# A change to a kernel

A Trainium2 kernel in raw Bass. Each change is traced through the code before it is run; then its result is given, and at the end why.

## The inputs

From the reference program:

~~~python
D_MODEL = 1024
BATCH = 1
SEQ = 256
DEPTH = 2
PLE_DIM = 256
D_FF = 2816
DA_QK_DIM = 64
DA_V_DIM = 2 * DA_QK_DIM
DA_HEADS = (D_MODEL // 2) // DA_V_DIM
DA_WIDTH = DA_HEADS * DA_V_DIM
SSM_GROUP = 16
SSM_WIDTH = D_MODEL // 4
SSM_GROUPS = SSM_WIDTH // SSM_GROUP
SSM_STATE = 64
SA_HEAD_DIM = 64
SA_WIDTH = D_MODEL // 4
SA_HEADS = SA_WIDTH // SA_HEAD_DIM
IDX_HEADS = 8
IDX_DIM = 32
TOPK_MAX = 256
REL_BUCKETS = 32
REL_MAX_DIST = 128
N_ATT_HEADS = DA_HEADS + SA_HEADS
Q_BLOCK = 128
D_MIX = DA_WIDTH + SSM_WIDTH + SA_WIDTH
ALPHA = (2 * DEPTH) ** 0.25
BETA = (8 * DEPTH) ** -0.25
LN_EPS = 1e-5
IN_SIZES = (DA_HEADS * 2 * DA_QK_DIM, DA_HEADS * 2 * DA_QK_DIM, DA_HEADS * DA_V_DIM,
            SSM_WIDTH,
            SA_HEADS * SA_HEAD_DIM, SA_HEAD_DIM, SA_HEAD_DIM,
            IDX_HEADS * IDX_DIM, IDX_DIM, IDX_HEADS)
IN_COLS = sum(IN_SIZES)
kernel_name = "hybrid_diffattn_s5_dsa_macaron_deepnorm"
~~~

The reference program's inputs, by name, type and shape:

~~~text
x: float32 [1, 256, 1024]
p: float32 [2, 1, 256, 256]
rel_bias: float32 [32, 8]
ffn1_w_gate: float32 [2, 1024, 2816]
ffn1_w_up: float32 [2, 1024, 2816]
ffn1_w_down: float32 [2, 2816, 1024]
ln1_g: float32 [2, 1024]
ln1_b: float32 [2, 1024]
w_in: float32 [2, 1024, 2472]
w_o: float32 [2, 1024, 1024]
da_lam_q1: float32 [2, 64]
da_lam_k1: float32 [2, 64]
da_lam_q2: float32 [2, 64]
da_lam_k2: float32 [2, 64]
da_subln_g: float32 [2, 128]
ssm_lam_re: float32 [2, 16, 64]
ssm_lam_im: float32 [2, 16, 64]
ssm_log_dt: float32 [2, 16]
ssm_b_re: float32 [2, 16, 64, 16]
ssm_b_im: float32 [2, 16, 64, 16]
ssm_c_re: float32 [2, 16, 16, 64]
ssm_c_im: float32 [2, 16, 16, 64]
ssm_d: float32 [2, 256]
ssm_w_glu: float32 [2, 256, 256]
ln2_g: float32 [2, 1024]
ln2_b: float32 [2, 1024]
ffn2_w_gate: float32 [2, 1024, 2816]
ffn2_w_up: float32 [2, 1024, 2816]
ffn2_w_down: float32 [2, 2816, 1024]
ple_w_proj: float32 [2, 256, 1024]
ple_w_gate: float32 [2, 1024, 1024]
ln3_g: float32 [2, 1024]
ln3_b: float32 [2, 1024]
~~~

## The kernel

This version passes the check below. Parts that the changes do not touch are left out, as marked.

~~~python
import math
from contextlib import ExitStack
import numpy as np
import concourse.bass as bass
from concourse import mybir
from concourse.alu_op_type import AluOpType as ALU
F32 = mybir.dt.float32
F32R = mybir.dt.float32r
ACT = mybir.ActivationFunctionType
AX = mybir.AxisListType
P = 128
D_MODEL, SEQ, DEPTH = 1024, 256, 2
PLE_DIM, D_FF = 256, 2816
KT = D_MODEL // P
NT = SEQ // P
DA_HEADS, DA_QK, DA_V = 4, 64, 128
SSM_GROUP, SSM_WIDTH, SSM_GROUPS, SSM_STATE = 16, 256, 16, 64
SA_HEADS, SA_DIM = 4, 64
IDX_HEADS, IDX_DIM = 8, 32
TOPK = SEQ // 4
REL_BUCKETS, REL_MAX_DIST = 32, 128
N_ATT = DA_HEADS + SA_HEADS
ALPHA = (2 * DEPTH) ** 0.25
LN_EPS = 1e-5
IN_SIZES = (512, 512, 512, SSM_WIDTH, 256, 64, 64, 256, 32, 8)
IN_COLS = sum(IN_SIZES)
C_Q, C_K, C_V, C_U, C_SQ, C_SK, C_SV, C_IQ, C_IK, C_IW = (sum(IN_SIZES[:i]) for i in range(10))
CHUNK = 256
CHUNKS = D_FF // CHUNK
WIN_GROUPS = 6
WIN_COLS = IN_COLS // WIN_GROUPS
assert CHUNKS * CHUNK == D_FF and WIN_COLS * WIN_GROUPS == IN_COLS and WIN_COLS % 2 == 0
A_FFN1, A_WIN = 0, CHUNKS
A_WO = A_WIN + WIN_GROUPS
A_GATE = A_WO + 2
A_FFN2 = A_GATE + 2
A_GROUPS = A_FFN2 + CHUNKS
B_FFN1, B_PROJ = 0, CHUNKS
B_FFN2 = B_PROJ + 1
B_GROUPS = B_FFN2 + CHUNKS
A_UNITS, B_UNITS = 4, 2
A_ALL, B_ALL = A_GROUPS * A_UNITS, B_GROUPS * B_UNITS
NEG = -1e30
TAKEN = -3e38
STATE_TILES = SSM_GROUPS // 2
UNITS = DA_HEADS * NT
TILE_ORDER = [*range(STATE_TILES // 2, STATE_TILES), *range(STATE_TILES // 2)]
MIX_ROWS = (0, 6, 2, 4)
SA_SCORES, SA_TURN, SA_OUT, SA_SCALE = {1: 1, 5: 0}, {3: 1, 7: 0}, {4: 1, 8: 0}, {5: 1, 9: 0}
BU_LATE, SCAN_LATE, C_LATE = {1: 6, 3: 7}, {0: 4, 2: 5, 4: 6, 6: 7}, {1: 3, 3: 4, 5: 5, 7: 6}
R_DT, R_G1, R_B1, R_G2, R_B2, R_RE, R_IM, R_D, R_SUB, ROWS = 0, 8, 16, 24, 32, 40, 48, 56, 58, 59
Q_G1, Q_B1, Q_G2, Q_B2, Q_MAG, Q_COS, Q_SIN, Q_FRE, Q_FIM, Q_MISC, NQ = range(11)
M_D, M_SUB, M_NLAM = 0, 2, 3
TWO_PI = 2 * math.pi
PI_A = 6.28125
PI_B = float(np.float32(round((TWO_PI - PI_A) * 2 ** 21) / 2 ** 21))
PI_C = float(np.float32(TWO_PI - PI_A - PI_B))
ROUND = 1.5 * 2 ** 23
def lam_init(layer):
    return 0.8 - 0.6 * math.exp(-0.3 * layer)
def bucket_selector():
    n = np.maximum(255 - np.arange(3 * P), 0)
    exact = REL_BUCKETS // 2
    nf = np.maximum(n, 1).astype(np.float32)
    large = exact + (np.log(nf / np.float32(exact)) / np.float32(math.log(REL_MAX_DIST / exact))
                     * np.float32(REL_BUCKETS - exact)).astype(np.int32)
    b = np.where(n < exact, n, np.minimum(large, REL_BUCKETS - 1))
    return (b[None, :] == np.arange(REL_BUCKETS)[:, None]).astype(np.float32)
def build(nc, a):
    ctx = ExitStack()
    with ctx:
        def sb(name, shape, dt=F32):
            return ctx.enter_context(nc.sbuf_tensor(name, shape, dt))
        def sem(name):
            return ctx.enter_context(nc.semaphore(name))
# ... lines 76 to 86 left out
        h = sb("h", [P, NT, CHUNK])
        bias = sb("bias", [P, N_ATT, SEQ])
        causal = sb("causal", [P, SEQ])
        ident = sb("ident", [P, P])
# ... lines 91 to 100 left out
        dt_row = sb("dt_row", [P, 2])
        prmT = sb("prmT", [P, ROWS])
        lp = sb("lp", [P, NQ, 8])
        small = sb("small", [P, 8, 8])
        lams = sb("lams", [P, 2])
        lam_consts = sb("lam_consts", [P, 2, DEPTH])
        stats = sb("stats", [P, NT, 2, 6])
        mv = sb("mv", [P, NT, 2])
        var, rstd = sb("var", [P, NT]), sb("rstd", [P, NT])
        mhalf = sb("mhalf", [P, 8])
        isc = sb("isc", [P, NT, SEQ])
        top8 = sb("top8", [P, NT, 8])
        sel = sb("sel", [P, NT, SEQ])
        wis = sb("wis", [P, NT, IDX_HEADS])
        da_e = sb("da_e", [P, 2, 2, SEQ])
        da_nm = sb("da_nm", [P, 2, 2])
        da_sum, da_r = sb("da_sum", [P, UNITS, 2]), sb("da_r", [P, UNITS, 2])
        aT = sb("aT", [P, 2, SEQ])
        junk = sb("junk", [P, P])
        ss, rms = sb("ss", [P, NT, DA_HEADS]), sb("rms", [P, NT, DA_HEADS])
        sa_nm, sa_sum = sb("sa_nm", [P, NT, SA_HEADS]), sb("sa_sum", [P, NT, SA_HEADS])
# ... lines 122 to 141 left out
        ps = ctx.enter_context(nc.psum_tensor("ps", [P, 8, 512], F32))
        GU, ACC, TR, MISC = 0, 2, 6, 7
        LN_BANKS = (0, 1, 6, 7)
        a_loaded = [sem(f"a_loaded{i}") for i in range(2)]
        b_loaded = [sem(f"b_loaded{i}") for i in range(2)]
        a_hi, a_lo, a_used = sem("a_hi"), sem("a_lo"), sem("a_used")
        b_hi, b_lo, b_used = sem("b_hi"), sem("b_lo"), sem("b_used")
        names = """x_loaded rows_loaded dtrow_loaded lamv_loaded sel_loaded ssm_loaded glu_loaded p_loaded
            gb_loaded gb_used ident_set causal_set dt_expanded rows_turned prm_out table_turned table_out table_stored
            bias_loaded bias_ready dt_exp sin_in sin_out lam_in lam_exp lp_ready
            x_ready turned lnT_scaled lnT_act actT_hi_ready actT_ready p_turned pT_hi_ready pT_ready
            gate_act h_ready h_turned hT_hi_ready hT_ready ffn_done acc_read var_ready rs_ready z_ready
            twiddles b_ready c_ready bc_turned in_out c_out x_updated
            win_done hp_ready kdup_ready ix_turned ix_out qk_turned qk_out ixs_done ixs_read sel_ready
            bu_done bu_out bu_used derot_ready y_ready prod_ready c_done
            das_done das_read da_max da_exp da_a da_turned da_aT da_o da_o_out ss_scaled rms_ready mix_da
            sas_done sas_read sa_max sa_exp sa_turned sa_aT_ready sa_o mix_sa
            y_full gelu_done glu_done glu_act ssm_out mix_turned mixT_hi wo_done
            proj_done gate_done gate_sig ple_done stored""".split()
        s = {n: sem(n) for n in names}
        block = ctx.enter_context(nc.Block())
        def mm3(pe, out, act_hi, act_lo, w_hi, w_lo, first, last):
            pe.matmul(out, act_hi, w_hi, start=first, stop=False)
            pe.matmul(out, act_hi, w_lo, start=False, stop=False)
            return pe.matmul(out, act_lo, w_hi, start=False, stop=last)
        def bc(ap, n):
            return ap.unsqueeze(ap.ndim).broadcast_to([*ap.shape, n])
        def rep(ap, n):
            return ap.unsqueeze(1).broadcast_to([ap.shape[0], n, *ap.shape[1:]])
        @block.sync
        def _(sp):
            def load(dst, src, done):
                return sp.dma_start(dst, src).then_inc(done, 16)
            def load_a(L, n, k, srcs):
                for half in range(2):
                    sp.wait_ge(a_lo, L * A_ALL + n * A_UNITS + (k * A_UNITS + 2 * half + 2))
                    for dst, src in srcs(4 * half):
                        load(dst, src, a_loaded[half])
            def load_b(L, m, k, src):
                for half in range(2):
                    sp.wait_ge(b_lo, L * B_ALL + m * B_UNITS + (k * B_UNITS + half + 1))
                    load(raw_b[:, half, :], src(half), b_loaded[half])
            def ffn(L, gate, up, down, a0, b0, small_loads=None, following=None):
                def gate_up(n, k, col):
                    def srcs(k0):
                        for i, w in enumerate((gate, up)):
                            yield (raw_a[:, k0:k0 + 4, i * CHUNK:(i + 1) * CHUNK],
                                   w[L, k0 * P:(k0 + 4) * P, bass.ds(col, CHUNK)]
                                   .rearrange("(k p) f -> p k f", p=P))
                    load_a(L, n, k, srcs)
                def down_rows(n, k, col):
                    load_b(L, n, k, lambda half: down[L, bass.ds(col + half * P, P), :])
                gate_up(0, a0, 0)
                if small_loads:
                    small_loads()
                with sp.Fori(0, CHUNKS - 1) as c:
                    col = sp.snap(c * CHUNK)
                    gate_up(c, a0 + 1, col + CHUNK)
                    down_rows(c, b0, col)
                if following:
                    following()
                down_rows(0, b0 + CHUNKS - 1, D_FF - CHUNK)
            def wide(w, L, c0, cols, pairs=(0, 2, 4, 6)):
                def srcs(k0):
                    for k in (k0 + 2, k0):
                        r = pairs[k // 2]
                        yield (raw_a[:, k:k + 2, 0:cols],
                               w[L, r * P:(r + 2) * P, c0:c0 + cols].rearrange("(k p) f -> p k f", p=P))
                return srcs
            def load_norm(L, g, b):
                load(gb[:, 0, :], g[bass.ds(L, 1), :].broadcast_to([P, D_MODEL]), s["gb_loaded"])
                load(gb[:, 1, :], b[bass.ds(L, 1), :].broadcast_to([P, D_MODEL]), s["gb_loaded"])
# ... lines 214 to 231 left out
                def load_w_in(i):
                    load_a(L, 0, A_WIN + i, wide(a["w_in"], L, (WIN_GROUPS - 1 - i) * WIN_COLS, WIN_COLS))
# ... lines 234 to 254 left out
        def _(pool):
            TT, MUL, ADD, SUB = pool.tensor_tensor, ALU.mult, ALU.add, ALU.subtract
            def load_setup(dst, src, done):
                pool.dma_start(dst, src).then_inc(done, 16)
# ... lines 259 to 278 left out
            pool.wait_ge(s["table_stored"], 16)
            pool.dma_start(bias[:, :, :], a["table_rows"]).then_inc(s["bias_loaded"], 16)
            pool.wait_ge(s["bias_loaded"], 16)
            TT(bias[:, :, :], bias[:, :, :], rep(causal[:, :], N_ATT), ADD)
            pool.drain().then_inc(s["bias_ready"], 1)
            def power(L, k):
                for t in range(NT):
                    pool.wait_ge(s["var_ready"], L * 6 + 2 * k + t + 1)
                    TT(rstd[:, t:t + 1], var[:, t:t + 1], mhalf[:, 0:1], ALU.pow).then_inc(s["rs_ready"], 1)
            def update_x(L, k):
                pool.wait_ge(s["gb_loaded"], L * 96 + 32 * (k + 1))
                for t in range(NT):
                    pool.wait_ge(s["z_ready"], L * 4 + 2 * k + t + 1)
                    TT(x[:, t, :], z[:, t, :], gb[:, 0, :], MUL)
                pool.drain()
                for t in range(NT):
                    ins = TT(x[:, t, :], x[:, t, :], gb[:, 1, :], ADD)
                pool.drain().then_inc(s["x_updated"], 1)
                pool.sem_inc(s["gb_used"], 1)
            def rms_power(L, pair):
                pool.wait_ge(s["ss_scaled"], L * 2 + pair + 1)
                q = slice(2 * pair, 2 * pair + 2)
                TT(rms[:, :, q], ss[:, :, q], mhalf[:, 0:4].rearrange("p (t h) -> p t h", t=NT),
                   ALU.pow).then_inc(s["rms_ready"], 1)
            with pool.Fori(0, DEPTH) as L:
# ... lines 304 to 306 left out
                pool.wait_ge(s["x_ready"], L * NT + NT)
                for part, (f0, f1, op) in enumerate(((fre, fim, SUB), (fim, fre, ADD))):
                    TT(b_tmp[:, 0, :, :], b_nat[:, 0, :, :], f0, MUL)
                    TT(b_tmp[:, 1, :, :], b_nat[:, 1, :, :], f1, MUL)
# ... lines 311 to 377 left out
        def _(act):
            def hi_unit(L, n, k, p, cols=512):
                act.wait_ge(a_loaded[p // 2], L * (A_GROUPS * 32) + n * 32 + (k + 1) * 32)
                act.wait_ge(a_used, L * A_ALL + n * A_UNITS + (k * A_UNITS + p + 1))
                act.activation(hi_a[:, 2 * p:2 * p + 2, 0:cols], raw_a[:, 2 * p:2 * p + 2, 0:cols], ACT.Copy).then_inc(a_hi, 1)
            def hi_b_unit(L, m, k, u):
                act.wait_ge(b_loaded[u], L * (B_GROUPS * 16) + m * 16 + (k + 1) * 16)
                act.wait_ge(b_used, L * B_ALL + m * B_UNITS + (k * B_UNITS + u + 1))
                act.activation(hi_b[:, u, :], raw_b[:, u, :], ACT.Copy).then_inc(b_hi, 1)
            def evict(bank, dst, turned, count, done, scale=None):
                act.wait_ge(s[turned], count)
                act.activation(dst, bank, ACT.Copy).then_inc(s[done], 1)
            def parameters(L):
                act.wait_ge(s["lam_in"], L + 1)
                act.activation(lams[:, :], lams[:, :], ACT.Exp).then_inc(s["lam_exp"], 1)
                act.wait_ge(s["prm_out"], L + 1)
                act.activation(small[:, 0, :], prmT[:, R_DT:R_DT + 8], ACT.Exp).then_inc(s["dt_exp"], 1)
                act.wait_ge(s["sin_in"], L + 1)
                act.activation(lp[:, Q_MAG, :], lp[:, Q_MAG, :], ACT.Exp)
                act.activation(lp[:, Q_SIN, :], small[:, 1, :], ACT.Sin)
                act.activation(lp[:, Q_COS, :], small[:, 1, :], ACT.Sin, scale=0.5).then_inc(s["sin_out"], 1)
            def ffn(L, a0, b0, f, following):
                base = f * CHUNKS
                def hidden(c, k):
                    act.wait_ge(a_used, L * A_ALL + c * A_UNITS + (A_UNITS + (a0 + k) * A_UNITS + A_UNITS))
                    act.wait_ge(s["h_turned"], L * 2 * CHUNKS + c + (base + k))
                    for t in range(NT):
                        act.activation(h[:, t, :], ps[:, GU + t, 0:CHUNK], ACT.Sigmoid).then_inc(s["gate_act"], 1)
                def hidden_hi(c, k, dst=hT_hi[:, :, :]):
                    act.wait_ge(s["h_turned"], L * 2 * CHUNKS + c + (base + k + 1))
                    act.activation(dst.rearrange("p a t -> p (a t)"), ps[:, TR, :],
                                   ACT.Copy).then_inc(s["hT_hi_ready"], 1)
                for p in range(3):
                    hi_unit(L, 0, a0 + 1, p)
                hidden(0, 0)
                if not f:
                    evict(ps[:, ACC, :], pT_hi[:, :, :].rearrange("p a t -> p (a t)"), "p_turned", L + 1, "pT_hi_ready")
                hi_unit(L, 0, a0 + 1, 3)
                for u in range(2):
                    hi_b_unit(L, 0, b0, u)
                if not f:
                    parameters(L)
                with act.Fori(1, CHUNKS - 1) as c:
                    hi_unit(L, c, a0 + 1, 0)
                    hidden_hi(c, -1)
                    hi_unit(L, c, a0 + 1, 1)
                    hi_unit(L, c, a0 + 1, 2)
                    hidden(c, 0)
                    hi_unit(L, c, a0 + 1, 3)
                    for u in range(2):
                        hi_b_unit(L, c, b0, u)
                c = CHUNKS - 1
                if following:
                    hi_unit(L, 0, a0 + c + 1, 0)
                hidden_hi(0, c - 1)
                if following:
                    hi_unit(L, 0, a0 + c + 1, 1)
                    hi_unit(L, 0, a0 + c + 1, 2)
                hidden(0, c)
                if following:
                    hi_unit(L, 0, a0 + c + 1, 3)
                hidden_hi(0, c, actT_hi[:, 0:2, :])
                for u in range(2):
                    hi_b_unit(L, 0, b0 + c, u)
            def act_hi(L, k, src, sem_in, count, scale=1.0):
                b = k % 4
                act.wait_ge(s[sem_in], count)
                act.activation(actT_hi[:, 2 * b:2 * b + 2, :].rearrange("p k t -> p (k t)"), src,
                               ACT.Copy).then_inc(s["actT_hi_ready"], 1)
            def norm_turned(L, k, g, b):
                def scaled(i):
                    act.wait_ge(s["turned"], L * 12 + 4 * (k + 1) + i + 1)
                    for kk in range(2):
                        c = 2 * i + kk
                        ins = act.activation(lnT[:, c, :], ps[:, LN_BANKS[i], kk * SEQ:(kk + 1) * SEQ], ACT.Identity,
                                             bias=lp[:, b, c:c + 1], scale=lp[:, g, c:c + 1])
                    ins.then_inc(s["lnT_act"], 1)
                for i in range(4):
                    if i < 2:
                        act.wait_ge(s["lnT_scaled"], L * 4 + 2 * k + i + 1)
                    else:
                        act.wait_ge(s["lnT_act"], L * 4 + 2 * k + i - 1)
                    act.activation(actT_hi[:, 2 * i:2 * i + 2, :], lnT[:, 2 * i:2 * i + 2, :],
                                   ACT.Copy).then_inc(s["actT_hi_ready"], 1)
                    if i + 2 < 4:
                        scaled(i + 2)
            with act.Fori(0, DEPTH) as L:
                for p in range(2):
                    hi_unit(L, 0, A_FFN1, p)
                for i in range(4):
                    act.wait_ge(s["turned"], L * 12 + i + 1)
                    act.activation(actT_hi[:, 2 * i:2 * i + 2, :].rearrange("p k t -> p (k t)"),
                                   ps[:, LN_BANKS[i], :], ACT.Copy).then_inc(s["actT_hi_ready"], 1)
                for p in range(2, 4):
                    hi_unit(L, 0, A_FFN1, p)
                ffn(L, A_FFN1, B_FFN1, 0, True)
                act.wait_ge(s["bc_turned"], L * 2 + 1)
                act.activation(inT[:, :, :, :].rearrange("p a r c -> p (a r c)"), ps[:, MISC, :],
                               ACT.Copy).then_inc(s["in_out"], 1)
                act.wait_ge(s["bc_turned"], L * 2 + 2)
                cT = ps[:, TR, :].rearrange("p (r j c) -> p r j c", r=2, c=32)
                for i, (r, sign) in enumerate(((0, 1.0), (0, -1.0), (1, -1.0))):
                    ins = act.activation(outT[:, :, i, :], cT[:, r, :, :], ACT.Copy, scale=sign)
                ins.then_inc(s["c_out"], 1)
                norm_turned(L, 0, Q_G1, Q_B1)
                def copy_out(bank, dst, turned, count, done):
                    act.wait_ge(s[turned], count)
                    act.activation(dst, bank, ACT.Copy).then_inc(s[done], 1)
                def bu_out(n):
                    if n == 0:
                        act.wait_ge(s["x_updated"], L * 2 + 1)
                    if n >= 2:
                        act.wait_ge(s["bu_used"], L * STATE_TILES + n - 1)
                    copy_out(ps[:, 6, :], bu_sb[:, n % 2, :, :].rearrange("p c t -> p (c t)"),
                             "bu_done", L * STATE_TILES + n + 1, "bu_out")
                def qk_out(n):
                    dst = (kT, qT)[n // 2][:, 2 * (n % 2):2 * (n % 2) + 2, :].rearrange("p a t -> p (a t)")
                    copy_out(ps[:, n % 2, :], dst, "qk_turned", L * 4 + n + 1, "qk_out")
# ... lines 496 to 529 left out
                qk_out(3)
                def mix_hi(n, bank, scale=1.0):
                    act.wait_ge(s["mix_turned"], L * 3 + n + 1)
                    act.activation(actT_hi[:, 2 * n:2 * n + 2, :].rearrange("p k t -> p (k t)"), ps[:, bank, :],
                                   ACT.Copy, scale=scale).then_inc(s["mixT_hi"], 1)
                sub = lp[:, Q_MISC, M_SUB:M_SUB + 1]
                for i in range(UNITS + 3):
                    if i < UNITS:
                        N = P * (i % 2 + 1)
# ... lines 539 to 557 left out
                    if i - 1 in SA_SCORES:
                        qb = SA_SCORES[i - 1]
                        N = P * (qb + 1)
                        act.wait_ge(s["sa_max"], L * 2 + (1 - qb) + 1)
                        for hd in range(SA_HEADS):
                            ins = act.activation(sa_e[:, hd, 0:N], sa_e[:, hd, 0:N], ACT.Exp,
                                                 bias=sa_nm[:, qb, hd:hd + 1], accum_out=sa_sum[:, qb, hd:hd + 1])
                        ins.then_inc(s["sa_exp"], 1)
                    if i in SA_TURN:
# ... lines 567 to 575 left out
                mix_hi(2, 0, sub)
                act.wait_ge(s["glu_done"], L + 1)
                act.activation(ysg.rearrange("p a t -> p (a t)"), ps[:, 6, :], ACT.Sigmoid).then_inc(s["glu_act"], 1)
                act.wait_ge(s["ssm_out"], L + 1)
                act.activation(actT_hi[:, 6:8, :], ysg, ACT.Copy).then_inc(s["mixT_hi"], 1)
                for p in range(4):
                    hi_unit(L, 0, A_WO + 1, p)
                for u in range(2):
                    hi_b_unit(L, 0, B_PROJ, u)
                for p in range(4):
                    hi_unit(L, 0, A_GATE, p)
                norm_turned(L, 1, Q_G2, Q_B2)
                for i in range(2):
                    for p in range(4):
                        hi_unit(L, 0, A_GATE + i + 1, p)
                    act.wait_ge(s["gate_done"], L * 2 + i + 1)
                    act.wait_ge(s["x_updated"], L * 2 + 2)
                    for t in range(NT):
                        act.activation(z[:, t, i * 512:(i + 1) * 512], ps[:, (GU, TR)[i] + t, :],
                                       ACT.Sigmoid).then_inc(s["gate_sig"], 1)
                ffn(L, A_FFN2, B_FFN2, 1, False)
        @block.vector
        def _(dve):
            TT, TS, STT = dve.tensor_tensor, dve.tensor_scalar, dve.scalar_tensor_tensor
            MUL, ADD, SUB, MAX = ALU.mult, ALU.add, ALU.subtract, ALU.max
            def flat(t):
                return t.rearrange("p a t -> p (a t)")
            def lo_unit(L, n, k, p, cols=512):
                dve.wait_ge(a_hi, L * A_ALL + n * A_UNITS + (k * A_UNITS + p + 1))
                q = slice(2 * p, 2 * p + 2)
                TT(lo_a[:, q, 0:cols], raw_a[:, q, 0:cols], hi_a[:, q, 0:cols].bitcast(F32), SUB).then_inc(a_lo, 1)
            def lo_b_unit(L, m, k, u):
                dve.wait_ge(b_hi, L * B_ALL + m * B_UNITS + (k * B_UNITS + u + 1))
                TT(lo_b[:, u, :], raw_b[:, u, :], hi_b[:, u, :].bitcast(F32), SUB).then_inc(b_lo, 1)
            re, im = prmT[:, R_RE:R_RE + 8], prmT[:, R_IM:R_IM + 8]
            sm = [small[:, i, :] for i in range(8)]
            def parameters_in(L):
                dve.wait_ge(s["lamv_loaded"], L * 64 + 64)
                for i in range(2):
                    TT(lamv[:, 2 * i, :], lamv[:, 2 * i, :], lamv[:, 2 * i + 1, :], MUL)
                dve.memset(lp[:, Q_MISC, :], 0.0)
                dve.drain()
                dve.tensor_reduce(lams[:, 0:1], lamv[:, 0, :], AX.X, ADD)
                dve.tensor_reduce(lams[:, 1:2], lamv[:, 2, :], AX.X, ADD).then_inc(s["lam_in"], 1)
                dve.tensor_copy(lp[:, Q_G1:Q_B2 + 1, :], prmT[:, R_G1:R_B2 + 8].rearrange("p (q k) -> p q k", k=8))
                dve.tensor_copy(lp[:, Q_MISC, M_D:M_D + 2], prmT[:, R_D:R_D + 2])
# ... lines 622 to 668 left out
            def ffn(L, a0, b0, f, following):
                base = f * CHUNKS
                def hidden(c, k):
                    for t in range(NT):
                        dve.wait_ge(s["gate_act"], L * 4 * CHUNKS + c * 2 + (2 * (base + k) + t + 1))
                        TT(h[:, t, :], h[:, t, :], ps[:, GU + t, 0:CHUNK], MUL)
                    dve.drain()
                    for t in range(NT):
                        TT(h[:, t, :], h[:, t, :], ps[:, GU + t, CHUNK:2 * CHUNK], MUL).then_inc(s["h_ready"], 1)
                def hidden_lo(c, k, hi=hT_hi[:, :, :], lo=hT_lo[:, :, :]):
                    dve.wait_ge(s["hT_hi_ready"], L * 2 * CHUNKS + c + (base + k + 1))
                    TT(flat(lo), ps[:, TR, :], flat(hi).bitcast(F32), SUB).then_inc(s["hT_ready"], 1)
                for p in range(3):
                    lo_unit(L, 0, a0 + 1, p)
                hidden(0, 0)
                if not f:
                    dve.wait_ge(s["rows_turned"], L + 1)
                    dve.tensor_copy(prmT[:, :], ps[:, ACC + 1, 0:ROWS]).then_inc(s["prm_out"], 1)
                    dve.wait_ge(s["pT_hi_ready"], L + 1)
                    TT(flat(pT_lo[:, :, :]), ps[:, ACC, :], flat(pT_hi[:, :, :]).bitcast(F32), SUB)\
                        .then_inc(s["pT_ready"], 1)
                    parameters_in(L)
                lo_unit(L, 0, a0 + 1, 3)
                for u in range(2):
                    lo_b_unit(L, 0, b0, u)
                if not f:
                    parameters(L)
                with dve.Fori(1, CHUNKS - 1) as c:
                    lo_unit(L, c, a0 + 1, 0)
                    hidden_lo(c, -1)
                    lo_unit(L, c, a0 + 1, 1)
                    lo_unit(L, c, a0 + 1, 2)
                    hidden(c, 0)
                    lo_unit(L, c, a0 + 1, 3)
                    for u in range(2):
                        lo_b_unit(L, c, b0, u)
                c = CHUNKS - 1
                if following:
                    lo_unit(L, 0, a0 + c + 1, 0)
                hidden_lo(0, c - 1)
                if following:
                    lo_unit(L, 0, a0 + c + 1, 1)
                    lo_unit(L, 0, a0 + c + 1, 2)
                hidden(0, c)
                if following:
                    lo_unit(L, 0, a0 + c + 1, 3)
                hidden_lo(0, c, actT_hi[:, 0:2, :], actT_lo[:, 0:2, :])
                for u in range(2):
                    lo_b_unit(L, 0, b0 + c, u)
            def residual(L, k, t, coef, eps):
                dve.wait_ge(s["ffn_done"], L * 6 + 2 * k + t + 1)
                for half in range(2):
                    q = slice(512 * half, 512 * half + 512)
                    STT(z[:, t, q], x[:, t, q], coef, ps[:, ACC + 2 * t + half, :], MUL, ADD)
                dve.drain().then_inc(s["acc_read"], 1)
                if t == 1 and k < 2:
                    normalise(L, k, 0)
                for half in range(2):
                    dve.bn_stats(stats[:, t, half, :], z[:, t, 512 * half:512 * half + 512])
                dve.drain()
                dve.bn_aggr(mv[:, t, :], stats[:, t, :, :].rearrange("p a b -> p (a b)"))
                dve.drain()
                TS(var[:, t:t + 1], mv[:, t, 1:2], eps, None, ADD).then_inc(s["var_ready"], 1)
            def normalise(L, k, t):
                dve.wait_ge(s["rs_ready"], L * 6 + 2 * k + t + 1)
                TS(z[:, t, :], z[:, t, :], mv[:, t, 0:1], rstd[:, t:t + 1], SUB, MUL).then_inc(s["z_ready"], 1)
            def norm(L, k, coef, eps):
                for t in range(NT):
                    residual(L, k, t, coef, eps)
                normalise(L, k, 1)
            def last_norm(L):
                for t in range(NT):
                    residual(L, 2, t, 2.0, 4 * LN_EPS)
                    if t == 0:
                        dve.wait_ge(s["gb_loaded"], L * 96 + 96)
                    STT(z[:, t, :], z[:, t, :], mv[:, t, 0:1], gb[:, 0, :], SUB, MUL)
                dve.drain()
                for t in range(NT):
                    dve.wait_ge(s["rs_ready"], L * 6 + 5 + t)
                    STT(x[:, t, :], z[:, t, :], rstd[:, t:t + 1], gb[:, 1, :], MUL, ADD)\
                        .then_inc(s["x_ready"], 1)
            def norm_turned(L, k, g, b):
                for i in (0, 1):
                    dve.wait_ge(s["turned"], L * 12 + 4 * (k + 1) + i + 1)
                    for kk in range(2):
                        c = 2 * i + kk
                        ins = TS(lnT[:, c, :], ps[:, LN_BANKS[i], kk * SEQ:(kk + 1) * SEQ],
                                 lp[:, g, c:c + 1], lp[:, b, c:c + 1], MUL, ADD)
                    ins.then_inc(s["lnT_scaled"], 1)
                base = (4, 8)[k]
                for i in range(4):
                    dve.wait_ge(s["actT_hi_ready"], L * 12 + base + i + 1)
                    q = slice(2 * i, 2 * i + 2)
                    TT(actT_lo[:, q, :], lnT[:, q, :], actT_hi[:, q, :].bitcast(F32), SUB).then_inc(s["actT_ready"], 1)
            dve.sem_inc(a_lo, A_UNITS)
            dve.sem_inc(b_lo, B_UNITS)
# ... lines 765 to 771 left out
            with dve.Fori(0, DEPTH) as L:
                for p in range(2):
                    lo_unit(L, 0, A_FFN1, p)
                for i in range(4):
                    dve.wait_ge(s["actT_hi_ready"], L * 12 + i + 1)
                    q = slice(2 * i, 2 * i + 2)
                    TT(flat(actT_lo[:, q, :]), ps[:, LN_BANKS[i], :], flat(actT_hi[:, q, :]).bitcast(F32),
                       SUB).then_inc(s["actT_ready"], 1)
                for p in range(2, 4):
                    lo_unit(L, 0, A_FFN1, p)
# ... lines 782 to 788 left out
                def index_round(n):
                    qb, half = 1 - n // 2, n % 2
                    N = P * (qb + 1)
                    dve.wait_ge(s["ixs_done"], L * 4 + n + 1)
                    q = slice(4 * half, 4 * half + 4)
                    STT(relu_w[:, q, 0:N], ps[:, 4:6, :].rearrange("p b (h t) -> p (b h) t", h=2)[:, :, 0:N], 0.0,
                        bc(wis[:, qb, q], N), MAX, MUL)
                    dve.drain().then_inc(s["ixs_read"], 1)
                    if half:
                        dve.tensor_reduce(isc[:, qb, 0:N], relu_w[:, :, 0:N].rearrange("p h s -> p s h"), AX.X, ADD)
                        dve.drain()
                        TT(isc[:, qb, 0:N], isc[:, qb, 0:N], causal[:, SEQ - N:SEQ], ADD)
                def strike_out(times):
                    for _ in range(times):
                        dve.drain()
                        for qb in range(NT):
                            N = P * (qb + 1)
                            dve.max(top8[:, qb, :], isc[:, qb, 0:N])
                        dve.drain()
                        for qb in range(NT):
                            N = P * (qb + 1)
                            dve.match_replace(isc[:, qb, 0:N], top8[:, qb, :], isc[:, qb, 0:N], TAKEN)
                def scan(n):
                    dve.wait_ge(s["derot_ready"], L * STATE_TILES + n + 1)
                    if n >= 2:
                        dve.wait_ge(s["prod_ready"], L * STATE_TILES + n - 1)
                    j = TILE_ORDER[n]
                    for c in range(2):
                        dve.tensor_tensor_scan(ys[:, n % 2, c, :], lp[:, Q_MAG, j:j + 1].broadcast_to([P, SEQ]),
                                               derot[:, c, :], 0.0, MUL, ADD)
                    dve.drain().then_inc(s["y_ready"], 1)
                for i in range(WIN_GROUPS):
# ... lines 821 to 850 left out
                    if i == 5:
# ... lines 852 to 854 left out
                        for qb in range(NT):
                            N = P * (qb + 1)
# ... lines 857 to 859 left out
                def rms_scaled(pair):
                    dve.wait_ge(s["da_o_out"], L * UNITS + 4 * pair + 4)
                    q = slice(2 * pair, 2 * pair + 2)
                    TS(ss[:, :, q], ss[:, :, q], 1.0 / DA_V, LN_EPS, MUL, ADD).then_inc(s["ss_scaled"], 1)
                def normalise_heads(pair):
                    dve.wait_ge(s["rms_ready"], L * 2 + pair + 1)
                    for t in range(NT):
                        m = hp[:, t, 2 * pair * DA_V:(2 * pair + 2) * DA_V].rearrange("p (h e) -> p h e", h=2)
                        TT(m, m, bc(rms[:, t, 2 * pair:2 * pair + 2], DA_V), MUL)
                    dve.drain().then_inc(s["mix_da"], 1)
                for i in range(UNITS + 3):
                    if i < UNITS:
                        hd, qb = i // 2, i % 2
                        N = P * (qb + 1)
# ... lines 874 to 881 left out
                    if 1 <= i <= UNITS:
                        u = i - 1
                        N = P * (u % 2 + 1)
# ... lines 885 to 903 left out
                    if i in SA_SCORES:
                        qb = SA_SCORES[i]
                        N = P * (qb + 1)
# ... lines 907 to 919 left out
                def mix_lo(n, bank, scaled):
                    dve.wait_ge(s["mixT_hi"], L * 4 + n + 1)
                    q = slice(2 * n, 2 * n + 2)
                    hi = flat(actT_hi[:, q, :]).bitcast(F32)
                    if scaled:
                        ins = STT(flat(actT_lo[:, q, :]), ps[:, bank, :], lp[:, Q_MISC, M_SUB:M_SUB + 1], hi, MUL, SUB)
                    else:
                        ins = TT(flat(actT_lo[:, q, :]), ps[:, bank, :], hi, SUB)
                    ins.then_inc(s["actT_ready"], 1)
# ... lines 929 to 940 left out
                dve.wait_ge(s["mixT_hi"], L * 4 + 4)
                TT(actT_lo[:, 6:8, :], ysg, actT_hi[:, 6:8, :].bitcast(F32), SUB).then_inc(s["actT_ready"], 1)
                for p in range(4):
                    lo_unit(L, 0, A_WO + 1, p)
# ... lines 945 to 966 left out
        def _(pe):
            def turn(out, src):
                return pe.transpose(out, src, ident[:, :])
            def wait_a(L, n, k, p):
                pe.wait_ge(a_lo, L * A_ALL + n * A_UNITS + (A_UNITS + k * A_UNITS + p + 1))
            def group(L, n, k, bank, cols, middle=None, acts=None):
                for p in range(A_UNITS):
                    wait_a(L, n, k, p)
# ... lines 975 to 982 left out
                    if p == 1 and middle:
                        middle()
            def rows2(L, m, k, hi, lo, first, last, done=None, middle=None):
                if not last:
                    for u in range(B_UNITS):
                        pe.wait_ge(b_lo, L * B_ALL + m * B_UNITS + (B_UNITS + k * B_UNITS + u + 1))
                        for t in range(NT):
                            for half in range(2):
                                q, w = slice(t * P, (t + 1) * P), slice(half * 512, half * 512 + 512)
                                ins = mm3(pe, ps[:, ACC + 2 * t + half, :], hi[:, u, q], lo[:, u, q],
                                          hi_b[:, u, w], lo_b[:, u, w], first and u == 0, False)
                        ins.then_inc(b_used, 1)
                        if u == 0 and middle:
                            middle()
                    return
                for u in range(B_UNITS):
                    pe.wait_ge(b_lo, L * B_ALL + m * B_UNITS + (B_UNITS + k * B_UNITS + u + 1))
                    for t in range(NT):
                        for half in range(2):
                            q, w = slice(t * P, (t + 1) * P), slice(half * 512, half * 512 + 512)
                            ins = mm3(pe, ps[:, ACC + 2 * t + half, :], hi[:, u, q], lo[:, u, q],
                                      hi_b[:, u, w], lo_b[:, u, w], first and u == 0, u == B_UNITS - 1)
                        if u == B_UNITS - 1:
                            ins.then_inc(s[done], 1)
                pe.drain().then_inc(b_used, 2)
            def ffn(L, a0, b0, f, before_down, after_first=None, acts=None):
                base = f * CHUNKS
                def turn_h(c, k):
                    pe.wait_ge(s["h_ready"], L * 4 * CHUNKS + c * 2 + 2 * (base + k + 1))
                    for u in range(2):
                        for t in range(NT):
                            ins = turn(ps[:, TR, u * SEQ + t * P:u * SEQ + (t + 1) * P], h[:, t, u * P:(u + 1) * P])
                    ins.then_inc(s["h_turned"], 1)
                def gate_up(c, k, middle=None, acts=None):
                    pe.wait_ge(s["h_ready"], L * 4 * CHUNKS + c * 2 + 2 * (base + k))
                    group(L, c, a0 + k, GU, 2 * CHUNK, middle, acts)
                def down(c, k, hi=hT_hi, lo=hT_lo, first=False, last=False, middle=None):
                    pe.wait_ge(s["hT_ready"], L * 2 * CHUNKS + c + (base + k + 1))
                    rows2(L, c, b0 + k, hi, lo, first, last, "ffn_done", middle)
                gate_up(0, 0, acts=acts)
                if after_first:
                    after_first()
                gate_up(0, 1, lambda: turn_h(0, 0))
                before_down()
                down(0, 0, first=True)
                with pe.Fori(2, CHUNKS - 1) as c:
                    gate_up(c, 0, lambda: turn_h(c, -1))
                    down(c, -1)
                c = CHUNKS - 1
                gate_up(0, c, lambda: turn_h(0, c - 1))
                down(0, c - 1, middle=lambda: turn_h(0, c))
                down(0, c, actT_hi, actT_lo, last=True)
            def turn_norm(L, k, src, ready):
                for t in range(NT):
                    ready(t)
                    for i in range(4):
                        for kk in range(2):
                            c = 2 * i + kk
                            ins = turn(ps[:, LN_BANKS[i], kk * SEQ + t * P:kk * SEQ + (t + 1) * P],
                                       src[:, t, c * P:(c + 1) * P])
                        if t == NT - 1:
                            ins.then_inc(s["turned"], 1)
            def wait_act(L, k):
                pe.wait_ge(s["actT_ready"], L * 16 + k)
# ... lines 1047 to 1055 left out
            with pe.Fori(0, DEPTH) as L:
                def input_ready(t):
                    pe.wait_ge(s["x_ready"], L * NT + t + 1)
                turn_norm(L, 0, x, input_ready)
                def turn_small():
                    pe.wait_ge(s["rows_loaded"], L * 128 + 128)
                    pe.wait_ge(s["dt_expanded"], L + 1)
                    pe.wait_ge(s["p_loaded"], L * 16 + 16)
                    for u in range(2):
                        for t in range(NT):
                            ins = turn(ps[:, ACC, u * SEQ + t * P:u * SEQ + (t + 1) * P], p_nat[:, t, u * P:(u + 1) * P])
                    ins.then_inc(s["p_turned"], 1)
                    pe.transpose(ps[:, ACC + 1, 0:ROWS], rows[0:ROWS, :], ident[0:ROWS, 0:ROWS])\
                        .then_inc(s["rows_turned"], 1)
                def small_out():
                    pe.wait_ge(s["prm_out"], L + 1)
                    pe.wait_ge(s["pT_ready"], L + 1)
# ... lines 1073 to 1079 left out
                pe.wait_ge(s["c_ready"], L + 1)
                pe.wait_ge(s["hT_ready"], L * 2 * CHUNKS + CHUNKS)
                for part in range(2):
                    for half in range(2):
                        ins = turn(ps[:, TR, (2 * part + half) * P:(2 * part + half + 1) * P],
                                   c_exp[:, part, half, :, :].rearrange("p q d -> p (q d)"))
                ins.then_inc(s["bc_turned"], 1)
                pe.wait_ge(s["in_out"], L + 1)
                pe.wait_ge(s["c_out"], L + 1)
                turn_norm(L, 1, z, lambda t: pe.wait_ge(s["z_ready"], L * 4 + t + 1))
                def turn_block(bank, c, t, src, c0):
                    return turn(ps[:, bank, c * SEQ + t * P:c * SEQ + (t + 1) * P], src[:, t, c0:c0 + P])
                def turn_pair(bank, src, c0, done):
                    for u in range(2):
                        for t in range(NT):
                            ins = turn_block(bank, u, t, src, c0 + u * P)
                    ins.then_inc(s[done], 1)
                def turn_tile(bank, c, src, c0):
                    for t in range(NT):
                        ins = turn_block(bank, c, t, src, c0)
                    return ins
                def index_round(n):
                    qb, half = 1 - n // 2, n % 2
                    N = P * (qb + 1)
# ... lines 1104 to 1126 left out
                def states_out(n):
                    j = TILE_ORDER[n]
                    if n == 0:
                        pe.wait_ge(s["ix_out"], L * 6 + 6)
                    pe.wait_ge(s["prod_ready"], L * STATE_TILES + n + 1)
                    r = slice(32 * (j % 4), 32 * (j % 4) + 32)
                    for k, (w, tw, part) in enumerate(((0, 0, 0), (1, 1, 1), (2, 1, 0), (2, 0, 1))):
                        ins = pe.matmul(ps[r, 7, (j // 4) * SEQ:(j // 4 + 1) * SEQ], outT[:, j, w, :],
                                        prod[:, tw, part, :], start=k == 0, stop=k == 3)
                    ins.then_inc(s["c_done"], 1)
# ... lines 1137 to 1184 left out
                for i in range(UNITS + 3):
                    if i < UNITS:
                        hd, qb = i // 2, i % 2
                        N = P * (qb + 1)
# ... lines 1189 to 1218 left out
                    if i in SA_SCORES:
                        qb = SA_SCORES[i]
                        N = P * (qb + 1)
# ... lines 1222 to 1256 left out
                def glu_products():
                    pe.wait_ge(s["gelu_done"], L + 1)
                    pe.wait_ge(s["glu_loaded"], L * 16 + 16)
                    for o in range(2):
                        for t in range(2):
                            ins = pe.matmul(ps[:, 6, o * SEQ:(o + 1) * SEQ], glu[:, t, o * P:(o + 1) * P],
                                            ys2[:, 1, t, :], start=t == 0, stop=t == 1)
                    ins.then_inc(s["glu_done"], 1)
                def project(i, kt, t):
                    q = slice(t * P, (t + 1) * P)
                    return mm3(pe, ps[:, ACC + 2 * t + i, :], actT_hi[:, kt, q], actT_lo[:, kt, q],
                               hi_a[:, kt, :], lo_a[:, kt, :], kt == 0, kt == KT - 1)
# ... lines 1269 to 1283 left out
                for t in range(NT):
                    for kt in range(KT):
                        if t == 0 and kt % 2 == 0:
                            wait_a(L, 0, A_WO + 1, kt // 2)
                        ins = project(1, kt, t)
                        if t == NT - 1 and kt % 2 and kt < KT - 1:
                            ins.then_inc(a_used, 1)
                    ins.then_inc(s["ffn_done"], 1)
                pe.drain().then_inc(a_used, 1)
                turn_norm(L, 2, z, lambda t: pe.wait_ge(s["z_ready"], L * 4 + 2 + t + 1))
                pe.wait_ge(s["acc_read"], L * 6 + 4)
                rows2(L, 0, B_PROJ, pT_hi, pT_lo, True, True, "proj_done")
                for i in range(2):
                    group(L, 0, A_GATE + i, (GU, TR)[i], 512, acts=12 if i == 0 else None)
                    pe.drain().then_inc(s["gate_done"], 1)
                pe.wait_ge(s["gate_sig"], L * 4 + 2)
                ffn(L, A_FFN2, B_FFN2, 1, lambda: pe.wait_ge(s["ple_done"], L * 4 + 4))
INS = ["x", "p", "rel_bias", "ffn1_w_gate", "ffn1_w_up", "ffn1_w_down", "ln1_g", "ln1_b", "w_in", "w_o",
       "da_lam_q1", "da_lam_k1", "da_lam_q2", "da_lam_k2", "da_subln_g", "ssm_lam_re", "ssm_lam_im", "ssm_log_dt",
       "ssm_b_re", "ssm_b_im", "ssm_c_re", "ssm_c_im", "ssm_d", "ssm_w_glu", "ln2_g", "ln2_b", "ffn2_w_gate",
       "ffn2_w_up", "ffn2_w_down", "ple_w_proj", "ple_w_gate", "ln3_g", "ln3_b"]
def kernel(**inputs):
# ... lines 1306 to 1309 left out
    for name in INS + ["selector"]:
        v = np.ascontiguousarray(inputs[name]) if name != "selector" else bucket_selector()
        arrays[f"in_{name}"] = v
        args[name] = nc.dram_tensor(f"in_{name}", v.shape, mybir.dt.from_np(v.dtype), kind="ExternalInput").ap()
    args["out"] = nc.dram_tensor("out_x", (1, SEQ, D_MODEL), F32, kind="ExternalOutput").ap()
    table = nc.dram_tensor("bias_table", (N_ATT, P, 3 * P), F32).ap()
# ... lines 1316 to 1321 left out
~~~

## The check

Each version is built for the chip and then run in the instruction-level simulator with its race detector on. The run must end, and the outputs must be finite and agree with the reference within bounds. A version can fail by a data race, a semaphore race, a deadlock, NaN or inf, wrong values, a read of memory that it has not written, or a refusal by the build. The simulator fills memory that was never written with NaN and refuses most reads of bytes that still belong to an earlier tile.

## Change 1, to the kernel above

~~~diff
--- before.py
+++ after.py
@@ -107,6 +107,7 @@
         stats = sb("stats", [P, NT, 2, 6])
         mv = sb("mv", [P, NT, 2])
         var, rstd = sb("var", [P, NT]), sb("rstd", [P, NT])
+        shift = sb("shift", [P, 2])
         mhalf = sb("mhalf", [P, 8])
         isc = sb("isc", [P, NT, SEQ])
         top8 = sb("top8", [P, NT, 8])
@@ -150,7 +151,7 @@
             gb_loaded gb_used ident_set causal_set dt_expanded rows_turned prm_out table_turned table_out table_stored
             bias_loaded bias_ready dt_exp sin_in sin_out lam_in lam_exp lp_ready
             x_ready turned lnT_scaled lnT_act actT_hi_ready actT_ready p_turned pT_hi_ready pT_ready
-            gate_act h_ready h_turned hT_hi_ready hT_ready ffn_done acc_read var_ready rs_ready z_ready
+            gate_act h_ready h_turned hT_hi_ready hT_ready ffn_done acc_read var_ready rs_ready shift_ready z0_ready z1_ready
             twiddles b_ready c_ready bc_turned in_out c_out x_updated
             win_done hp_ready kdup_ready ix_turned ix_out qk_turned qk_out ixs_done ixs_read sel_ready
             bu_done bu_out bu_used derot_ready y_ready prod_ready c_done
@@ -285,10 +286,13 @@
                 for t in range(NT):
                     pool.wait_ge(s["var_ready"], L * 6 + 2 * k + t + 1)
                     TT(rstd[:, t:t + 1], var[:, t:t + 1], mhalf[:, 0:1], ALU.pow).then_inc(s["rs_ready"], 1)
+                    if t == 0 and k < 2:
+                        pool.drain()
+                        TT(shift[:, 1:2], shift[:, 0:1], rstd[:, 0:1], MUL).then_inc(s["shift_ready"], 1)
             def update_x(L, k):
                 pool.wait_ge(s["gb_loaded"], L * 96 + 32 * (k + 1))
                 for t in range(NT):
-                    pool.wait_ge(s["z_ready"], L * 4 + 2 * k + t + 1)
+                    pool.wait_ge(s[f"z{t}_ready"], L * 2 + k + 1)
                     TT(x[:, t, :], z[:, t, :], gb[:, 0, :], MUL)
                 pool.drain()
                 for t in range(NT):
@@ -444,6 +448,10 @@
                 act.wait_ge(s[sem_in], count)
                 act.activation(actT_hi[:, 2 * b:2 * b + 2, :].rearrange("p k t -> p (k t)"), src,
                                ACT.Copy).then_inc(s["actT_hi_ready"], 1)
+            def normalise(L, k):
+                act.wait_ge(s["shift_ready"], L * 2 + k + 1)
+                act.activation(z[:, 0, :], z[:, 0, :], ACT.Identity, bias=shift[:, 1:2],
+                               scale=rstd[:, 0:1]).then_inc(s["z0_ready"], 1)
             def norm_turned(L, k, g, b):
                 def scaled(i):
                     act.wait_ge(s["turned"], L * 12 + 4 * (k + 1) + i + 1)
@@ -470,6 +478,7 @@
                                    ps[:, LN_BANKS[i], :], ACT.Copy).then_inc(s["actT_hi_ready"], 1)
                 for p in range(2, 4):
                     hi_unit(L, 0, A_FFN1, p)
+                act.activation(small[:, 7, 0:1], small[:, 7, 0:1], ACT.Sigmoid)
                 ffn(L, A_FFN1, B_FFN1, 0, True)
                 act.wait_ge(s["bc_turned"], L * 2 + 1)
                 act.activation(inT[:, :, :, :].rearrange("p a r c -> p (a r c)"), ps[:, MISC, :],
@@ -479,6 +488,7 @@
                 for i, (r, sign) in enumerate(((0, 1.0), (0, -1.0), (1, -1.0))):
                     ins = act.activation(outT[:, :, i, :], cT[:, r, :, :], ACT.Copy, scale=sign)
                 ins.then_inc(s["c_out"], 1)
+                normalise(L, 0)
                 norm_turned(L, 0, Q_G1, Q_B1)
                 def copy_out(bank, dst, turned, count, done):
                     act.wait_ge(s[turned], count)
@@ -582,7 +592,10 @@
                     hi_unit(L, 0, A_WO + 1, p)
                 for u in range(2):
                     hi_b_unit(L, 0, B_PROJ, u)
-                for p in range(4):
+                for p in range(2):
+                    hi_unit(L, 0, A_GATE, p)
+                normalise(L, 1)
+                for p in range(2, 4):
                     hi_unit(L, 0, A_GATE, p)
                 norm_turned(L, 1, Q_G2, Q_B2)
                 for i in range(2):
@@ -721,21 +734,19 @@
                     q = slice(512 * half, 512 * half + 512)
                     STT(z[:, t, q], x[:, t, q], coef, ps[:, ACC + 2 * t + half, :], MUL, ADD)
                 dve.drain().then_inc(s["acc_read"], 1)
-                if t == 1 and k < 2:
-                    normalise(L, k, 0)
                 for half in range(2):
                     dve.bn_stats(stats[:, t, half, :], z[:, t, 512 * half:512 * half + 512])
                 dve.drain()
                 dve.bn_aggr(mv[:, t, :], stats[:, t, :, :].rearrange("p a b -> p (a b)"))
                 dve.drain()
+                if t == 0:
+                    TS(shift[:, 0:1], mv[:, 0, 0:1], -1.0, None, MUL)
                 TS(var[:, t:t + 1], mv[:, t, 1:2], eps, None, ADD).then_inc(s["var_ready"], 1)
-            def normalise(L, k, t):
-                dve.wait_ge(s["rs_ready"], L * 6 + 2 * k + t + 1)
-                TS(z[:, t, :], z[:, t, :], mv[:, t, 0:1], rstd[:, t:t + 1], SUB, MUL).then_inc(s["z_ready"], 1)
             def norm(L, k, coef, eps):
                 for t in range(NT):
                     residual(L, k, t, coef, eps)
-                normalise(L, k, 1)
+                dve.wait_ge(s["rs_ready"], L * 6 + 2 * k + 2)
+                TS(z[:, 1, :], z[:, 1, :], mv[:, 1, 0:1], rstd[:, 1:2], SUB, MUL).then_inc(s["z1_ready"], 1)
             def last_norm(L):
                 for t in range(NT):
                     residual(L, 2, t, 2.0, 4 * LN_EPS)
@@ -1086,7 +1097,7 @@
                 ins.then_inc(s["bc_turned"], 1)
                 pe.wait_ge(s["in_out"], L + 1)
                 pe.wait_ge(s["c_out"], L + 1)
-                turn_norm(L, 1, z, lambda t: pe.wait_ge(s["z_ready"], L * 4 + t + 1))
+                turn_norm(L, 1, z, lambda t: pe.wait_ge(s[f"z{t}_ready"], L * 2 + 1))
                 def turn_block(bank, c, t, src, c0):
                     return turn(ps[:, bank, c * SEQ + t * P:c * SEQ + (t + 1) * P], src[:, t, c0:c0 + P])
                 def turn_pair(bank, src, c0, done):
@@ -1290,7 +1301,7 @@
                             ins.then_inc(a_used, 1)
                     ins.then_inc(s["ffn_done"], 1)
                 pe.drain().then_inc(a_used, 1)
-                turn_norm(L, 2, z, lambda t: pe.wait_ge(s["z_ready"], L * 4 + 2 + t + 1))
+                turn_norm(L, 2, z, lambda t: pe.wait_ge(s[f"z{t}_ready"], L * 2 + 2))
                 pe.wait_ge(s["acc_read"], L * 6 + 4)
                 rows2(L, 0, B_PROJ, pT_hi, pT_lo, True, True, "proj_done")
                 for i in range(2):
~~~

### Trace

1. The diff, hunk by hunk.
- Hunk 1: new SBUF tensor `shift` [128, 2] fp32, 8 bytes per partition.
- Hunk 2: `z_ready` is replaced by `shift_ready`, `z0_ready`, `z1_ready`, two more semaphores.
- Hunk 3 (GpSimd): `power` gains a drain and `shift[:, 1:2] = shift[:, 0:1] * rstd[:, 0:1]` for t == 0, k < 2; `update_x` waits on `z{t}_ready` at `L * 2 + k + 1`.
- Hunk 4 (ScalarE): new `normalise`, an Identity activation in place on `z[:, 0, :]`, bias `shift[:, 1:2]`, scale `rstd[:, 0:1]`.
- Hunk 5 (ScalarE): a Sigmoid in place on `small[:, 7, 0:1]` before the first `ffn` of each layer.
- Hunk 6: `normalise(L, 0)` after `c_out`.
- Hunk 7: `normalise(L, 1)` between `hi_unit` p = 1 and p = 2 of `A_GATE`.
- Hunk 8 (VectorE): the tile 0 normalise is removed; `shift[:, 0:1] = -mv[:, 0, 0:1]` for t == 0; `norm` normalises tile 1 only and raises `z1_ready`.
- Hunks 9 and 10 (TensorE): the two `turn_norm` waits move to `z0_ready` and `z1_ready`.

2. Arithmetic and operands. ScalarE computes `z * rstd + shift[1]` with `shift[1] = (-mean) * rstd`, which equals `(z - mean) * rstd`. Bias and scale are [128, 1] fp32 SBUF operands, the same form as `bias=lp[:, b, c:c + 1], scale=lp[:, g, c:c + 1]`. The GpSimd multiply has SBUF operands only. The Trainium skill ("Trainium Architecture — The Big Picture") gives 256 semaphores per core, of which some are reserved; the names list holds under a hundred entries plus ten others, so two more should fit.

3. Semaphore counts. `shift_ready` rises once for k = 0 and once for k = 1: values 1, 2 in layer 0 and 3, 4 in layer 1. ScalarE waits for `L * 2 + k + 1` = 1, 2, 3, 4. `z0_ready` rises once per `normalise`, `z1_ready` once per `norm`; `last_norm` never raised `z_ready` and raises neither. GpSimd waits 1, 2, 3, 4 on each; TensorE waits `L * 2 + 1` = 1, 3 and `L * 2 + 2` = 2, 4. `norm` waits `rs_ready` at `L * 6 + 2 * k + 2` = 2, 4, 8, 10, the old value for t = 1. Each semaphore has one producing engine, and every count matches.

4. Is `shift` written before it is read? VectorE writes `shift[:, 0:1]` after the `dve.drain()` that follows `bn_aggr`, so `mv` is complete. The write itself carries no increment; the next VectorE instruction, the `var` TS, raises `var_ready`, and GpSimd waits on that before the multiply. The Trainium skill ("PSUM — Partial Sum Buffer") calls the VectorE queue strict FIFO, which is an order of issue; it does not state completion order for VectorE. This edge rests on the following instruction's increment and stays a possible weakness, not a certain one. `rstd[:, 0:1]` reaches the multiply behind `pool.drain()`, and `shift_ready` sits on the multiply itself, so ScalarE's bias and scale are both complete.

5. Overwrites of `shift` and `rstd`. The k = 1 write of `shift[:, 0:1]` follows `ffn_done` count 3, which follows `turn_norm(L, 1, z, ...)`, which waits on `z0_ready`, raised by the activation that waited on `shift_ready`. For k = 2 the write (harmless, unread) follows `ffn_done` count 5, behind `turn_norm(L, 2, ...)` and `z0_ready` = `L * 2 + 2`. The same chains protect `shift[:, 1:2]` and `rstd[:, 0:1]` against ScalarE's reads.

6. Can ScalarE's write of `z[:, 0, :]` meet VectorE's `bn_stats` read? The chain is `bn_stats`, `dve.drain()`, `var_ready`, `shift_ready`, activation; the drain closes it. Tile 1 occupies other bytes. The removed block took the `rs_ready` wait for t = 0 with it; VectorE no longer reads `rstd[:, 0:1]` in `norm`, so nothing depended on it.

7. Deadlock? `normalise(L, 0)` needs `ffn_done` count `L * 6 + 1`, raised in the last `down`, whose `hidden_hi` and `hi_b_unit` inputs come earlier on ScalarE. TensorE's `bc_turned` transposes follow `ffn` and do not wait on `z0_ready`. It also needs GpSimd to reach `power(L, 0)`; the order of GpSimd's calls is in lines left out. `normalise(L, 1)` stands behind `hi_unit(A_GATE, 0)` and `(A_GATE, 1)`, which wait on `a_used` for the `A_WO + 1` units; TensorE raises those at kt = 1 and 3 of t = 1, before `turn_norm(L, 2, ...)` and independent of `z0_ready`. `lo_unit(A_WO + 1, p)` precedes on VectorE. No cycle shows in the printed lines.

8. The new Sigmoid: who writes `small[:, 7, 0:1]` before its first read? The line `act.activation(small[:, 7, 0:1], small[:, 7, 0:1], ACT.Sigmoid)` reads its input. At L = 0 its neighbours on ScalarE are `hi_unit(L, 0, A_FFN1, 3)` before and `hi_unit(L, 0, a0 + 1, 0)` after; it has no wait of its own. The printed writer of `small` on ScalarE is `act.activation(small[:, 0, :], ...)` in `parameters(L)`, row 0 only, and it is called inside `ffn`, after the new line.

9. VectorE's access to `small`. `sm = [small[:, i, :] for i in range(8)]` names row 7. The body of VectorE's `parameters` is left out, as are the setup lines 765 to 771 and GpSimd's setup. Its call site is printed: inside `ffn`, after `hidden(0, 0)`, which waits `gate_act` ≥ 1 and 2 at L = 0. `gate_act` is raised by ScalarE's `hidden(0, 0)`, which comes after the new Sigmoid in ScalarE's program. `parameters_in` sits behind the same wait. So any write of `sm[7]` from these two functions in layer 0 comes after the new read on every schedule. No printed memset or DMA names `small`.

10. Consequence at L = 0. By the printed lines, 128 × 4 bytes of `small` row 7, column 0 are read with nothing having written them. They hold the NaN fill; Sigmoid of NaN would put NaN back in the same place. That value feeds no printed output, so the fault is the read itself, met before the first gate activation of layer 0.

11. A race on the same bytes instead? In layer 0, a later VectorE write of `sm[7]` is behind `gate_act`, raised by a later ScalarE instruction. In layer 1 the Sigmoid follows `turned` counts 13 to 16, behind `x_ready`, which VectorE raises after several drains that follow `parameters(0)`. The in-place rewrite once per layer has no near ScalarE neighbour on those bytes. A race here is at most possible, and later.

12. Weighing. The normalisation move is consistent in counts (step 3), buffer reuse (steps 5, 6) and progress (step 7); its soft point is the `shift[:, 0:1]` edge of step 4, which is only a possible race and is met after the whole first FFN. The unwritten read of `small[:, 7, 0:1]` occurs on every schedule, at the start of layer 0, ahead of any changed normalisation code. It ranks first. The NaN fill could be reported as a non-finite value instead, which ranks second. The forecast is a failure by a read of memory that was never written.

Verdict before the run: it reads memory that it has not written, or goes out of bounds (chance of passing: 17 in 100).

### Result

The version read memory that it had not written, or went out of bounds.

~~~text
RuntimeError: Attempt to read data for sbuf tensor small (id: 42) accessed memory that's uninitialized
~~~

## Trying a fix

Steps 8 to 10 already found this fault: the message's `small` (id 42) is the tensor whose element `small[:, 7, 0:1]` the new Sigmoid reads unwritten in layer 0. The activation needs a written source; `ident` qualifies, since TensorE's transposes read it before raising the awaited `turned`.

~~~diff
--- before.py
+++ after.py
@@ -479,5 +479,5 @@
                 for p in range(2, 4):
                     hi_unit(L, 0, A_FFN1, p)
-                act.activation(small[:, 7, 0:1], small[:, 7, 0:1], ACT.Sigmoid)
+                act.activation(small[:, 7, 0:1], ident[:, 0:1], ACT.Sigmoid)
                 ffn(L, A_FFN1, B_FFN1, 0, True)
                 act.wait_ge(s["bc_turned"], L * 2 + 1)
~~~

The Sigmoid now reads a column that TensorE used before `turned`, so no unwritten byte is read, and no count or space changes. The destination stays in row 7 of `small`, whose users are partly left out. The larger risk was hidden by the early stop: `normalise(L, 1)` stands before the third and fourth `A_GATE` units, and a deadlock follows if VectorE's left-out order wants those before its second norm. A pass is more likely. Chance of passing: 77 in 100.

The patched version passed the check.

The run confirms that `ident[:, 0:1]` is written before the Sigmoid reads it, and that the deadlock the forecast feared does not arise; the patched version was not run on a chip. The patch cures the unwritten read, adds no wait and gives up no part of the change. The writer of `ident` and the users of `small` row 7 stand partly in left-out lines. A column of `x`, complete behind the same `turned` waits, would also serve as the source.

## Why change 1 failed

The deciding rule is the check's: an activation on fp32 data may not read memory that has never been written, even where its result is unwanted. Before the change no ScalarE instruction stood at this place, and its printed accesses to `small` were a write of row 0 and two reads of row 1.

The added line is likely a warm-up for the Sigmoid table load; by the Trainium skill ("ScalarE: Activation LUTs"), a function's table set has to be active before the function can run. No printed line reads the result, so likely only the checker objects to the unpatched line, but the users of `sm` are not printed, and neither version was run on a chip.

The trace in hindsight. Steps 8 to 10 decided it and hold. One count in step 2 is false: the names list holds 102 entries before the change and 104 after it, not under a hundred; with the ten others that is 114, which the build accepted, so its conclusion stands. Step 9 rested on left-out setup code and the left-out `parameters` body; the failing run bears out that nothing there writes those bytes earlier. Step 12's doubt is settled: the read is refused, not carried on as NaN. Step 7 rested on the unprinted order of GpSimd's calls; the patched version ends, so no deadlock arises in the simulator. The `shift[:, 0:1]` edge of step 4, signalled by the following `var_ready` increment, stands unchanged in the patched version; the race detector accepted it, which settles nothing about the chip.

To carry over. When a change adds an instruction that reads memory, find the writer of its input bytes at its first execution, even where its result is unwanted, as with an in-place activation on a scratch column. A scratch tensor first filled later in the loop body is still unwritten on the first trip.
